# A change to a kernel

A Trainium2 kernel in raw Bass. Each change is traced through the code before it is run; then its result is given, and at the end why.

## The inputs

From the reference program:

~~~python
D_MODEL = 2048
BATCH = 1
SEQ = 256
DEPTH = 1
N_MEM = 256
D_MIX = 2 * D_MODEL
D_SSD = D_MIX // 2
D_SC = D_MIX - D_SSD
SSD_HEADDIM = 64
SSD_HEADS = D_SSD // SSD_HEADDIM
SSD_GROUPS = 4
SSD_STATE = 128
SSD_CONV = 4
SSD_CHUNK = 256
D_XBC = D_SSD + 2 * SSD_GROUPS * SSD_STATE
DT_MIN = 1e-3
DT_MAX = 1e-1
SC_CONV = 3
SC_GROUPS = 16
XA_HEADS = 4
XA_HEADDIM = 128
D_XA = XA_HEADS * XA_HEADDIM
D_FF = ((8 * D_MODEL + 3 * 256 - 1) // (3 * 256)) * 256
NORM_EPS = 1e-5
D_IN_PROJ = D_SSD + D_XBC + SSD_HEADS + 3 * D_SC
IN_SPLITS = [D_SSD,
             D_SSD + D_XBC,
             D_SSD + D_XBC + SSD_HEADS,
             D_SSD + D_XBC + SSD_HEADS + D_SC,
             D_SSD + D_XBC + SSD_HEADS + 2 * D_SC]
D_MIX_2 = D_MODEL
D_POOL = D_MIX_2 // 4
D_HYENA = 3 * D_MIX_2 // 8
D_GMLP = D_MIX_2 - D_POOL - D_HYENA
POOL_WINDOWS = (2, 4, 8, 16)
N_POOL_GROUPS = len(POOL_WINDOWS)
POOL_GROUP_DIM = D_POOL // N_POOL_GROUPS
HYENA_GROUP_DIM = 128
CHUNK = 128
def setup_inputs(seed=0):
    out = dict(first_inputs(seed))
    for name, value in second_inputs(seed + 1).items():
        if name != "x":
            out[name + "_2"] = value
    return out
def setup_inputs(seed=0):
    import zlib
    import numpy as np
    out = dict(_drawn_inputs(seed))
    spreads = {}
    factors = {'ssd_conv_b': 3.171,
     'd_skip': 6.956,
     'ssd_norm': 4.543,
     'sc_norm': 4.616,
     'mem_norm': 8.0,
     'norm_xa': 8.0,
     'norm_ffn': 4.46,
     'pool_b_2': 6.734,
     'hy_short_b_2': 8.0,
     'hy_filt_freq1_2': 8.0,
     'hy_filt_freq2_2': 23.059,
     'gm_ln_g_2': 3.082,
     'gm_ln_b_2': 8.0,
     'ffn_conv_b_2': 5.179,
     'norm_ffn_2': 3.046}
    for name, (base, spread) in spreads.items():
        noise = np.random.default_rng([zlib.crc32(name.encode()), seed]).standard_normal(out[name].shape)
        drawn = base * np.exp(spread * noise) if base else spread * noise
        out[name] = __import__('jax').numpy.asarray(drawn.astype(out[name].dtype))
    for name, factor in factors.items():
        out[name] = (out[name] * factor).astype(out[name].dtype)
    return out
~~~

## The kernel

This version passes the check below. Parts that the changes do not touch are left out, as marked.

~~~python
import concourse.bass as bass
from concourse import mybir
F32 = mybir.dt.float32
F32R = mybir.dt.float32r
ALU = mybir.AluOpType
ACT = mybir.ActivationFunctionType
AX = mybir.AxisListType
D = 2048
FT = 44
UN = 1024
NRAW = 4
NW = 4
AHEAD = 3
SC = 128.0 ** -0.5
PARAMS = [
    ("norm_mix", 16), ("conv_w", 96), ("conv_b", 24), ("ssd_norm", 16), ("d_skip", 16),
    ("sc_w", 48), ("sc_norm", 16), ("mem_norm", 16), ("norm_xa", 16), ("norm_ffn", 16),
    ("norm_final", 16), ("norm_mix_2", 16), ("pool_b", 4), ("pool_scale", 4), ("hy_w", 54),
    ("hy_b", 18), ("hy_skip", 6), ("norm_ffn_2", 16), ("fc_w", 264), ("fc_b", 88),
    ("dt_bias", 1), ("a_log", 1), ("f_b1", 1), ("f_fr1", 1), ("f_b2", 1),
    ("f_fr2", 1), ("rcnt", 64),
]
POFF = {}
# ... lines 24 to 27 left out
NPAR = _o
MAP = {}
# ... lines 30 to 35 left out
NWORDS = _o
class Col:
    def __init__(self, n, kind, i, src, c, groups, X, w, kn, ph, pair):
        self.n, self.kind, self.i, self.src, self.c = n, kind, i, src, c
        self.groups, self.X, self.w, self.kn, self.ph = groups, X, w, kn, ph
        self.pair = n % 2 if pair is None else pair
        self.before = self.behind = None
class Waits:
    def __init__(self, e):
        self.e, self.passed = e, {}
    def wait_ge(self, sem, n):
        if self.passed.get(id(sem), 0) < n:
            self.e.wait_ge(sem, n)
            self.passed[id(sem)] = n
EVAC = ("k", "u", "c", "b", "bc", "xs", "z", "q", "gate", "up", "hv", "hx1", "hx0", "pool", "gu")
CONV = {"c": 3, "bc": 4, "xs": 4, "hv": 3, "hx1": 3, "hx0": 3, "gate2": 3, "up2": 3}
PATTERN = {2: "CCCCCCCC", 3: "CCSSCSSC"}
USUAL = "SCSSCSSC"
NG = 9
NS = 5
def columns():
    cols, units = [], []
    def add(kind, i, src, c, groups, X, ph, w=256, kn=4, pair=None, run=True):
        col = Col(len(cols), kind, i, src, c, list(groups), X, w, kn, ph, pair)
        col.before = ([None] + [d for d in cols if d.pair == col.pair])[-1]
        cols.append(col)
        if run:
            units.extend((col, g) for g in col.groups)
        return col
# ... lines 65 to 102 left out
    def group(q, ph):
        col = add("G", q, "w_gu", q - 2, (), "1", ph, w=512, pair=4, run=False)
        pattern = PATTERN.get(q, USUAL)
        summed = iter(range(pattern.count("S")))
        plain = iter(range(pattern.count("S"), 8))
        for kind in pattern:
            if kind == "S":
                j = next(summed)
                units.extend((col, (part, j)) for part in "bacd")
            else:
                j = next(plain)
                units.extend((col, ("C", k)) for k in (2 * j, 2 * j + 1))
        return col
# ... lines 116 to 129 left out
    def ffn2(ph, wg, wu, wd, after):
        done = 0
        for p in range(FT // 2):
            add("gate", 22 + p, wg, p, range(4), "1", ph)
            add("up", 22 + p, wu, p, range(4), "1", ph)
            while done < 4 and chunks[done][-1] < 2 * p:
                turned("o", chunks[done], wd, ph)
                done += 1
        turned("o", chunks[4], wd, ph)
        turned("on", chunks[5], wd, after)
    def turned(kind, chunk, wd, ph):
        for c in range(4):
            add(kind, c, wd, c, [k // 2 for k in chunk[::2]], "F1", ph, w=512, kn=2, pair=c if c > 1 else None)
    ffn1(2, "w_gate", "w_up", "w_down", 3)
    for kind, base, n in (("hv", 8, 3), ("hx1", 5, 3), ("gv", 14, 0), ("hx0", 2, 3), ("pool", 0, 2), ("gu", 11, 3)):
# ... lines 145 to 156 left out
        col.first, col.last = mine[0], mine[-1]
    return cols, units
COLS, UNITS = columns()
NU = len(UNITS)
def part(u):
    c, g = UNITS[u]
    return g[0] if c.kind == "G" else None
# ... lines 164 to 179 left out
LOADS, SLOT, FREE, NTH = loads()
GROUPS = [c for c in COLS if c.kind == "G"]
def jobs(u):
    c, (what, j) = UNITS[u]
    if what == "C":
        return [("P2", (j, 0), 1), ("P4", (j, 1), 1), ("P3", (j, 0), 0), ("P8", (j, 1), 0)]
    return {"b": [("P3", ("S", 3), 0), ("P2", (2 * j + 1, 0), 1)],
            "a": [("P1", (2 * j, 0), 0)],
            "c": [("P5", ("S", 0), 0), ("P7", ("S", 2), 1)],
            "d": [("P6", ("S", 1), 0), ("P4", (2 * j + 1, 1), 1)]}[what]
U_DEEP = [GROUPS[1].first, [c for c in COLS if c.kind == "rn" and c.ph == 3][0].first]
NDEEP = 3
def ring():
    order, slots, before, last = list(range(NW)), [], [], {}
# ... lines 194 to 204 left out
WSLOT, WBEFORE = ring()
ENDS = {}
# ... lines 207 to 211 left out
def of(kind):
    return [c for c in COLS if c.kind == kind]
def convs(col):
    return CONV.get(col.kind + "2" if col.kind in ("gate", "up") and col.ph == 4 else col.kind, 0)
def tables():
    ev = cv = rt = rd = 0
# ... lines 218 to 221 left out
        if c.kind in EVAC:
# ... lines 223 to 230 left out
        if c.kind in ("o", "on") and c.c < 2:
# ... lines 232 to 238 left out
        if c.kind in ("r", "rn"):
# ... lines 240 to 243 left out
EVN, CVN, RTN, RDN, PREV = tables()
U_OSC = [[c for c in COLS if c.src == "w_osc"][7].last, [c for c in COLS if c.src == "w_osc"][-1].last]
U_OSSD = [c for c in COLS if c.src == "w_ossd"][-1].last
U_X1 = [max(c.last for c in COLS if c.X == "1" and c.ph == ph) for ph in range(5)]
U_O = [c for c in COLS if c.src == "w_o"][-1].last
U_V = of("v")[0].last
U_O0 = [c for c in COLS if c.src == "w_o"][0].first
U_DOWN = [[c for c in COLS if c.src == w] for w in ("w_down", "w_down_2")]
U_SUM = {c.i: max([u for u in range(c.first, c.last) if part(u) == "d"], default=None) for c in GROUPS}
U_OUT2 = [c for c in COLS if c.src == "w_out_2"][-1].last
SSD0 = {}
def slot_reader(f, kt):
    if kt < 16:
        return U_O if f == 0 else U_OUT2
    return [c for c in U_DOWN[f] if c.groups[0] * c.kn <= kt - 16 < (c.groups[-1] + 1) * c.kn][-1].last
def schedule():
    at = {}
    def put(s, piece, i):
        at.setdefault(s, []).append((piece, i))
# ... lines 263 to 267 left out
    step = 0
# ... lines 269 to 279 left out
            put(step, "tc", u)
        if part(u) == "a":
            put(step, "td", u - 1)
    put(GROUPS[0].first + 5, "spill", 0)
    put(GROUPS[0].first + 6, "spill", 1)
    for j in range(NS):
        s = GROUPS[0].first + 6 + 2 * j
        if j:
            put(s, "sb2", j - 1)
        put(s, "sb0", j)
# ... lines 290 to 292 left out
    for c in GROUPS:
# ... lines 294 to 303 left out
        put(e + 2, "gsum3", c)
        put(e + 2, "gsilu1", c)
        put(e + 3, "gprod", c)
        put(e + 4, "gtr", c)
        put(e + 5, "gsplit", c)
    for k, step in enumerate((0, 0, 1, 1, 3, 3, 4, 4, 5, 6, 6, 7)):
        put(step, "xgain", 4 + k)
    for p, step in enumerate((2, 2, 3, 4, 5, 5, 6, 7)):
        put(step, "nsq", (0, p))
    put(8, "nadd", 0)
    put(9, "nmm", 0)
    def root(step, ni, d=(0, 1, 1, 2)):
        put(step, "nfin", ni)
        put(step + d[0], "nroot", ni)
        put(step + d[1], "nfinb", ni)
        put(step + d[2], "nbc", ni)
        put(step + d[3], "ntr", ni)
        put(step + d[3] + 1, "nrs", ni)
    root(10, 0)
    for st in range(2):
# ... lines 324 to 335 left out
        if c.kind in ("gate", "up"):
            es = max(es, U_O + 7 if c.ph == 2 else U_OUT2 + 7)
        if c.kind in EVAC:
# ... lines 339 to 359 left out
        if c.kind in ("bc", "xs"):
# ... lines 361 to 428 left out
        if c.kind in ("o", "on") and c.c < 2:
# ... lines 430 to 480 left out
        if c.kind in ("hv", "hx1", "hx0"):
# ... lines 482 to 522 left out
            put(e + 3, "umul", c)
            put(e + 4, "umulh", c)
    for step in at:
        at[step].sort(key=lambda p: (p[0] not in ("ev", "res", "resn", "ores", "vcopy", "vgelu", "nrs", "nrs2") and p != ("nadd", 0)) + (p[0] == "ssd3"))
    return at
ONE = [(k, 0, m) for k in range(8) for m in range(2)]
EVEN = [(k, i, m) for k in range(4) for i in range(2) for m in range(2)]
HEAD = ([(k, i, m) for m in range(2) for k in range(2) for i in range(2)] + [(2, i, m) for m in range(2) for i in range(2)] +
        EVEN[12:])
TWOS = [(k, i, m) for k in range(4) for m in range(2) for i in range(2)]
OTHER = {"nmm", "nmm2", "ntr", "ntr2", "snt", "bmm", "dt5", "cbm", "ssd0", "ssd3", "sn0", "fz1m", "fz2m", "fhm", "fkm", "ztm", "zfm", "zim",
         "gmm", "pool1", "att0", "att3", "htr", "gtr"}
def unit_orders():
    broken = {s + 1: {piece for piece, i in PLAN[s]} & OTHER for s in STEPS if s >= 0}
    starts = sorted({0, *(s for s, other in broken.items() if other and s < NU),
                     *(u for u in range(1, NU) if UNITS[u - 1][0].src in ("w_v", "w_o", "w_down_2", "w_gv1", "w_gu") and
                       UNITS[u][0].src != UNITS[u - 1][0].src)})
    order = []
    for a, b in zip(starts, starts[1:] + [NU]):
        if broken.get(a, set()) - {"bmm", "fhm"}:
            order += [TWOS if q == 0 else HEAD if q % 4 == 1 else EVEN for q in range(b - a)]
        else:
            order += [HEAD if q % 4 == 0 else EVEN for q in range(b - a)]
    order[0] = EVEN
    return order
PLAN = schedule()
STEPS = sorted(PLAN)
ORDER = unit_orders()
XCH = ((0, 1), (1, 2), (2, 4), (4, 8), (8, 12), (12, 16))
def halves(u):
    return 4 * u + 4 if u < 2 else u + 7
def program(nc, T_):
    guards = []
    def sem(name):
        g = nc.semaphore(name)
        guards.append(g)
        return g.__enter__()
    BASE = (nc.sbuf_base + 31) // 32 * 32
    slab = nc.sbuf_tensor("slab", [128, NWORDS + 8], F32)
    slab.__enter__()
    def at(name, words, dt=F32, base=None):
        return nc.alloc_sbuf_tensor_at(name, [128, words], dt, offset=4 * MAP[base or name] + BASE)
    hT = at("hT", 4096)
    X1 = at("X1", 8192, F32R)
    XG = at("XG", 8192, F32R)
# ... lines 568 to 573 left out
    ones = at("ones", 128)
    gg = at("gg", 16)
    Tt = at("T", 13 * 256)
    Rt = at("R", 6 * 264)
    RS = at("RS", 512)
    A = at("A", 13824)
    XM = at("XM", 13824, F32R, base="A")
    pguards = [nc.psum_tensor(f"ps{i}", [128, 512], F32) for i in range(8)]
# ... lines 582 to 584 left out
    d_part = [sem(f"d_part{i}") for i in range(4)]
    d_par0, d_par, d_ident, d_mask, d_f1, d_f2, d_b2 = (sem("d_" + n) for n in ("par0", "par", "ident", "mask", "f1", "f2", "b2"))
    d_out = [sem(f"d_out{i}") for i in range(3)]
    hi, lo, mm, mm0, mmv = sem("hi"), sem("lo"), sem("mm"), sem("mm0"), sem("mmv")
    evA, evD, evS, cvA, cvV = (sem(n) for n in ("evA", "evD", "evS", "cvA", "cvV"))
    rA, rD, rP = sem("rA"), sem("rD"), sem("rP")
    mh, ml, x1h, x1l = sem("mh"), sem("ml"), sem("x1h"), sem("x1l")
    bsh, bsl, yh, yl, oh, ol, ph, pl, poh, pol, hoh, hol, guh, gul = (sem(n) for n in (
        "bsh", "bsl", "yh", "yl", "oh", "ol", "ph", "pl", "poh", "pol", "hoh", "hol", "guh", "gul"))
    sq, acc, fold, nmm, nsq, nv = (sem(n) for n in ("sq", "acc", "fold", "nmm", "nsq", "nv"))
    sq2, acc2, fold2, nmm2, fA, fv, hA, hP = (sem(n) for n in ("sq2", "acc2", "fold2", "nmm2", "fA", "fv", "hA", "hP"))
    s_ones, s_pad, s_gg, vc = (sem(n) for n in ("ones", "pad", "gg", "vc"))
    d_tok, tsq, nbc, ntr, nrs = [sem(f"d_tok{i}") for i in range(2)], sem("tsq"), sem("nbc"), sem("ntr"), sem("nrs")
    snb, snt, snc = (sem(n) for n in ("snb", "snt", "snc"))
    cG, bG, bsq, bsqV, gn, brA, br = (sem(n) for n in ("cG", "bG", "bsq", "bsqV", "gn", "brA", "br"))
# ... lines 600 to 604 left out
    qk, sm, dv, ex, pt, ptc, pv = (sem(n) for n in ("qk", "sm", "dv", "ex", "pt", "ptc", "pv"))
# ... lines 606 to 611 left out
    htP, htA, og, outA, outV = (sem(n) for n in ("htP", "htA", "og", "outA", "outV"))
    tS, gE, gD, gT, sbA, sbV = ex, sm, dv, qk, pt, ptc
    TS, GE, GD, GT, SBA, SBV = 8, 16, 16, 4, 4, 4
    def gE0(c):
        return GE + sum(3 if U_SUM[d.i] else 2 for d in GROUPS[:c.i - 2])
    def gD0(c):
        return GD + sum(10 if U_SUM[d.i] else 2 for d in GROUPS[:c.i - 2])
    def P(name, i=0, p=128):
        return par[0:p, POFF[name] + i:POFF[name] + i + 1]
    def a_(off, n, p=128):
        return A[0:p, off:off + n]
    def tile(i, n=1):
        return Tt[:, 256 * i:256 * (i + n)]
    def EVb(c, i=0, n=1):
        return tile(2 * (c.n % 2) + i, n)
    def Sb(c, i=0, n=1):
        return tile(4 + 2 * (c.n % 2) + i, n)
    def Rb(c, i):
        k = 2 * (c.n % 2) + i
        return Rt[:, 264 * k:264 * k + 264]
    def hp(q, st):
        return hT[:, 1024 * q + 512 * st:1024 * q + 512 * st + 512]
    def ocol(a, st, n=1):
        return vT[:, 160 + a + st:160 + a + st + n]
    gfin = lambda q: a_(4096 + 512 * q, 512)
    def bank(c, i):
        return banks[2 * c.pair + i]
    def dx(k):
        return d_x[[k < b for a, b in XCH].index(True)]
    def hk(k, n=1):
        return hT[:, k * 256:(k + n) * 256]
    def Xhi(X, k):
        return X[:, k * 512:k * 512 + 256]
    def Xlo(X, k):
        return X[:, k * 512 + 256:k * 512 + 512]
    def rsb(ni):
        i = (ni + 1) % 2
        return RS[:, 256 * i:256 * i + 256]
# ... lines 650 to 654 left out
    def gbank(c, key):
        if c.i == 2:
            gate, up = [d for d in COLS if d.kind in ("gate", "up") and d.ph == 2][-2:]
            return {"P2": bank(gate, 0), "P4": bank(gate, 1), "P3": bank(up, 0), "P8": bank(up, 1)}[key]
        return banks[{"P1": 0, "P6": 1, "P5": 2, "P7": 3, "P2": 4, "P3": 5, "P4": 6, "P8": 7}[key]]
    def tbank(c, m):
        return banks[m if c.i == 2 else 4 + m]
    def source(u):
        r, what = SLOT[u] % NRAW, part(u)
        if what == "c":
            return Tc
        if what == "d":
            return Td
        return raw[:, r * UN + (512 if what == "a" else 0):(r + 1) * UN]
    def slot(low, u):
        r = WSLOT[u]
        if r < NW:
            return (wl if low else wh)[:, r * UN:(r + 1) * UN]
        o = 7168 + UN * (r - NW) + NDEEP * UN * low
        return XM[:, o:o + UN]
    def parted(low, u):
        return slot(low, u)[:, 0:512 if part(u) == "a" else UN]
    spilled = nc.dram_tensor("filters", (128, 4096), F32).ap()
# ... lines 678 to 680 left out
    MORD = (0, 1, 2, 3, 12, 13, 14, 15, 4, 5, 6, 7, 8, 9, 10, 11)
    kT = lambda i: a_(12288 + 256 * i, 256)
    vv = lambda mt: Gf[:, 2048 + 512 * mt:2560 + 512 * mt]
    VC = of("v")[0]
# ... lines 685 to 688 left out
    XS = lambda j: a_(2048 + 256 * (j % 8), 256)
    ZS = lambda j: a_(4096 + 256 * (j % 8), 256)
    BT = lambda g: a_(6144 + 256 * g, 256)
    CT = lambda g: a_(7168 + 256 * g, 256)
# ... lines 693 to 701 left out
    acs_dram = nc.dram_tensor("acs_rows", (16, 512), F32).ap()
# ... lines 703 to 707 left out
    PT = lambda hd: Gf[:, 6144 + 512 * hd:6656 + 512 * hd]
    st_ = lambda hd, st, i: a_(13312 + 16 * hd + 8 * st + i, 1)
    KS = a_(0, 3072).rearrange("p (m c) -> p m c", m=4)
# ... lines 711 to 728 left out
    def norm_of(c):
        return 1 if c.kind == "k" else c.ph + 1 if c.ph else 0
    def kt_in(kt):
        return kt if kt < 8 else kt - 36
    def pl_in(kt):
        if kt < 8:
            return kt
        return 2 * (kt // 4) + kt % 4 // 2 + 4 if kt < FT else kt - FT + 8 + 2 * NG
    def ev_done(c):
        if c.kind == "r":
            return rP, RTN[c.n]
        if c.kind == "rn":
            return (acc2, c.i) if c.i < 7 else (nmm2, 1)
        return evD, EVN[c.n]
    def s_done(c):
        n = 2 * c.i + 2
        if c.kind == "rn":
            return (acc, 7 * c.ph + c.i) if c.i < 7 else (nmm, c.ph + 1)
        return {"c": (cG, n), "b": (bG, n), "bc": (xbc, n), "xs": (xbc, n + 8), "gate": (pr, kt_in(n - 1) + 1), "up": (pl, pl_in(n - 1) + 1),
                "hx1": (zm, n), "pool": (pV, 7 * n), "gu": (gul, n)}[c.kind]
    def xtile(c, k):
        if c.X == "M":
            return XM, k, ml, MORD.index(k) + 1
        if c.X == "1":
            return X1, k, x1l, 16 * c.ph + k + 1
        if c.X == "S":
            return XG, k, bsl, k + 1
        if c.X == "Y":
            return XG, k, yl, k + 1
        if c.X == "O":
            return XG, k, ol, k + 1
        if c.X == "Z":
            return (XG, k, *((pol, k + 1) if k < 4 else (hol, k - 3) if k < 10 else (gul, k - 9)))
        return XG, k % 16, pl, pl_in(FT * int(c.X[1]) + k) + 1
    def ev_out(c, i):
        if c.kind == "k":
            return kT(2 * c.i + i)
        if c.kind == "u":
            return Uo[i]
        if c.kind == "z":
            return ZS(2 * c.i + i)
        if c.kind == "q":
            return qT(2 * c.i + i)
        if c.kind != "c" and convs(c):
            return Rb(c, i)[:, 3:259]
        return Sb(c, i)
    def conv_out(c, i):
        if c.kind == "c":
            return Co[i]
        if c.kind == "hv":
            return zT(2 * c.i + i)
        if c.kind == "hx0":
            return x0(2 * c.i + i)
        return Sb(c, i)
    def conv_of(c, i):
        n = 2 * c.i + i
        return {"c": (1, "sc_w", 16, n, None), "bc": (0, "conv_w", 24, 16 + n, "conv_b"), "xs": (0, "conv_w", 24, n, "conv_b"),
                "hv": (2, "hy_w", 18, 12 + n, "hy_b"), "hx1": (2, "hy_w", 18, 6 + n, "hy_b"), "hx0": (2, "hy_w", 18, n, "hy_b"),
                "gate": (2, "fc_w", 88, n - 44, "fc_b"), "up": (2, "fc_w", 88, n, "fc_b")}[c.kind]
    def col_of(ni, a, n=2):
        return vT[:, 64 + 8 * ni + a:64 + 8 * ni + a + n]
    def col2(a):
        return vT[:, 112 + a:114 + a]
    def cols_sn(g, a):
        return vT[:, 120 + 8 * g + a:122 + 8 * g + a]
    def sbank(g):
        return banks[7 if g == 3 else 6]
    def sn_at(g, n):
        if g < 2:
            return 5 * g + n
        return 9 + g if n == 1 else 11 + 4 * (g - 2) + n
    def nbank(ni):
        return banks[4 if ni in (2, 4, 5) else 6]
    def spread(ni):
        return tile(8 if ni == 0 else 10 if ni == 1 else 9)
    def norm_gain(ph, k):
        if ph == 3:
            return gg[:, k:k + 1]
        return P({1: "norm_xa", 2: "norm_ffn", 4: "norm_ffn_2"}[ph], k)
    def sq_of(ni, p, c):
        if p == 0:
            return tile(8, 2)
        return Sb(c, 0, 2) if c else tile(4 + 2 * (p % 2), 2)
    def no(ni):
        return ni - (ni > 1)
    RN = {c.ph + 1: [d for d in COLS if d.kind == "rn" and d.ph == c.ph] for c in of("rn")}
    MEAN = 1.0 / D
    EPS = [1e-5, 1e-5, 1e-5, 1e-5, 1e-5, 1e-6, 1e-6]
    def sync(e):
        w = Waits(e)
        def load(n):
            src, a, b = LOADS[n]
            r = n % NRAW
            if n >= NRAW:
                u, t = FREE[n - NRAW]
                w.wait_ge(lo, halves(u))
                if t:
                    w.wait_ge(tS, TS + t)
            e.dma_start(raw[:, r * UN:(r + 1) * UN], T_[src][a, b]).then_inc(d_raw[r], 16)
        def loadx(n):
            a, b = XCH[n]
            e.dma_start(hT[:, 256 * a:256 * b], T_["xT"][:, 256 * a:256 * b]).then_inc(d_x[n], 16)
# ... lines 831 to 839 left out
        for s in STEPS:
            for piece, i in PLAN[s]:
# ... lines 842 to 885 left out
                if piece == "gload":
                    w.wait_ge(mm, U_OUT2 + 1)
                    e.dma_start(a_(4096, 2048), T_["gfin"].to_broadcast([128, 2048])).then_inc(d_b2, 16)
                if piece == "bload":
                    w.wait_ge(fl, 6)
                    w.wait_ge(fV, 35)
                    w.wait_ge(mm, U_DOWN[0][-1].last + 1)
                    for dst, name in ((IF, "dftI"), (ws, "gm_ws"), (bs, "gm_bs"), (wp, "pool_w"), (gain2, "gm_gb")):
                        e.dma_start(dst, T_[name]).then_inc(d_b2, 16)
# ... lines 895 to 898 left out
        for st, waits, a, b in ((0, ((outA, 2),), 0, 2), (0, ((outV, 2),), 2, 4), (1, ((outV, 3),), 2, 3), (1, ((outA, 3),), 0, 1),
                                (1, ((outV, 4),), 3, 4)):
# ... lines 901 to 907 left out
    def tensor(e):
        w = Waits(e)
        w.wait_ge(s_ones, 1)
        for n in range(9):
            e.matmul(banks[7][:, 0:128], ones[:, :], ones[:, :], start=True, stop=True)
        def group(u):
            c, (what, j) = UNITS[u]
            w.wait_ge(lo, halves(u))
            for key, (k, h), half in jobs(u):
                b = gbank(c, key)[:, :]
                first, last = ENDS[c.i, key]
                if u == first:
                    if c.i == 2:
                        w.wait_ge(evD, EVN[GROUPS[0].n - (1 if key in ("P3", "P8") else 2)])
                    elif c.i == 3:
                        if key in ("P2", "P3", "P4", "P8"):
                            w.wait_ge(fV, 35)
                            w.wait_ge(fl, 6)
                        else:
                            w.wait_ge(pl, 10)
                    elif key in ("P2", "P3", "P4", "P8"):
                        w.wait_ge(gD, gD0(c) - (2 if U_SUM[c.i - 1] else 0))
                        w.wait_ge(pl, 8 + 2 * (c.i - 2))
                    else:
                        pair = 0 if key in ("P1", "P6") else 1
                        w.wait_ge(rD, RDN[[d for d in COLS if d.kind == "r" and d.n < c.n and d.pair == pair][-1].n])
                if k == "S":
                    w.wait_ge(sbV, SBV + 5 * j + 5)
                    xh, xl = (Sx(j)[:, p + 128 * h:p + 128 * h + 128] for p in (0, 512))
                else:
                    w.wait_ge(x1l, 16 * c.ph + k + 1)
                    xh, xl = (X1[:, 512 * k + p + 128 * h:512 * k + p + 128 * h + 128] for p in (0, 256))
                W1, W2 = (slot(low, u)[:, 512 * half:512 * half + 512] for low in range(2))
                e.matmul(b, xh, W1, start=u == first, stop=False)
                e.matmul(b, xh, W2, start=False, stop=False)
                t = e.matmul(b, xl, W1, start=False, stop=u == last)
            t.then_inc(mm, 1)
        def unit(u, tiles=range(8), halves_=(0, 1)):
            c, g = UNITS[u]
# ... lines 947 to 953 left out
            elif u == c.first and c.before:
                p = c.before
                if p.kind == "v":
                    w.wait_ge(vc, 2 * p.i + 2)
                elif p.kind == "gv":
                    w.wait_ge(vg_s, 2 * p.i + 2)
# ... lines 960 to 966 left out
                else:
                    w.wait_ge(evD, EVN[p.n])
            if u > 1:
                w.wait_ge(lo, halves(u))
            H, L = slot(0, u), slot(1, u)
            st, sp = u == c.first, u == c.last
            if c.src == "w_gv1":
# ... lines 974 to 984 left out
            elif c.w == 512:
# ... lines 986 to 996 left out
                if u == NU - 1 and halves_[-1] == 0:
                    t.then_inc(mm0, 1)
                if u == U_V and halves_[-1] == 0:
                    t.then_inc(mmv, 1)
            elif c.src == "w_o":
                for kk in [k for k in tiles if k < 4]:
                    X, kx, s, n = xtile(c, kk)
# ... lines 1004 to 1010 left out
            else:
                order = ONE if c.w == 128 else ORDER[u]
                for kk, i, low in order:
                    X, kx, s, n = xtile(c, g * c.kn + kk)
                    if u < 2:
                        w.wait_ge(lo, 4 * u + kk + 1)
                    w.wait_ge(s, n)
                    b0 = kk * c.w + 128 * i
# ... lines 1019 to 1024 left out
            if tiles[-1] >= c.kn - 1 and halves_[-1] == 1:
                t.then_inc(mm, 1)
        def values(i, mt):
            w.wait_ge(ptc, i + 1)
            w.wait_ge(vc, mt + 1)
            t = e.matmul(banks[4 + i][:, 0:256], vv(mt)[:, 128 * i:128 * i + 128], PT(i)[:, 256 * mt:256 * mt + 256],
                         start=(mt == 0), stop=(mt == 1))
            if mt:
                t.then_inc(pv, 1)
        def turn(dst, src, n=128, p=128):
            return e.transpose(dst, src, ident[0:p, 0:p])
# ... lines 1036 to 1269 left out
    def scalar(e):
        w = Waits(e)
        def copy(out, in_, scale=1.0):
            return e.activation(out, in_, ACT.Copy, scale=scale)
        e.dma_start(par[:, 0:16], T_["par"][:, 0:16]).then_inc(d_par0, 16)
        w.wait_ge(s_ones, 1)
        copy(a_(11392, 1), ones[:, 0:1])
        for n in range(2):
            a, b = XCH[n]
            e.dma_start(hT[:, 256 * a:256 * b], T_["xT"][:, 256 * a:256 * b]).then_inc(d_x[n], 16)
        for s in STEPS:
            for piece, i in PLAN[s]:
                if piece == "split0":
                    w.wait_ge(*((d_part[min(i, 2)], 16) if i < 4 else (d_raw[1], 16)))
                    copy(wh[:, 256 * i:256 * i + 256], raw[:, 256 * i:256 * i + 256]).then_inc(hi, 1)
                if piece == "split":
                    if part(i) in ("c", "d"):
                        w.wait_ge(tS, TS + 3 * NTH[i] + (1 if part(i) == "c" else 3))
                    else:
                        n, r = SLOT[i], SLOT[i] % NRAW
                        w.wait_ge(d_raw[r], 16 * (n // NRAW + (r > 0)))
                    if WBEFORE[i] is not None:
                        w.wait_ge(mm, WBEFORE[i] + 1)
                    if WSLOT[i] >= NW:
                        w.wait_ge(d_spill, 128)
                    copy(parted(0, i), source(i)).then_inc(hi, 1)
                if piece == "mgain":
                    for k in MORD[i:i + 2]:
                        w.wait_ge(d_part[k // 4], 32 if k < 12 else 16)
# ... lines 1299 to 1305 left out
                if piece == "gain":
                    for n in range(2):
                        k = 2 * i.i + n
                        w.wait_ge(rD, RDN[i.n] - 1 + n)
                        w.wait_ge(mm, U_X1[i.ph - 1] + 1)
                        if i.ph == 3:
                            w.wait_ge(s_gg, 1)
                        copy(Xhi(X1, k), hk(k), norm_gain(i.ph, k)).then_inc(x1h, 1)
                if piece == "tsq":
# ... lines 1315 to 1371 left out
                if piece == "nrs2":
                    w.wait_ge(nmm2, 2)
                    w.wait_ge(evS, EVN[[c for c in COLS if c.src == "w_up"][-1].n])
                    copy(rsb(3), banks[5][:, 256:512]).then_inc(fA, 1)
                if piece == "hscale":
# ... lines 1377 to 1386 left out
                if piece == "osq":
                    for st in range(2):
# ... lines 1389 to 1391 left out
                        else:
                            w.wait_ge(mm, i.last + 1)
                            src = bank(i, st)[:, :]
                        if i.c:
                            w.wait_ge(sq, 39 + 2 * i.c + st)
                        e.activation(tile(8 + 2 * st, 2), src, ACT.Square, accum_out=ocol(2 * i.c, st)).then_inc(sq, 1)
                if piece == "opre":
                    w.wait_ge(s_ones, 1)
                    w.wait_ge(nv, 30)
                    e.activation(vT[:, 8:9], ones[:, 0:1], ACT.Sqrt)
                if piece == "ofin":
                    for st in range(2):
                        w.wait_ge(*((mm, NU) if st else (mm0, 1)))
                        w.wait_ge(sq, 45 + st)
                        e.activation(tile(8 + 2 * st, 2), bank(i, st)[:, :], ACT.Square, accum_out=ocol(6, st)).then_inc(sq, 1)
                        w.wait_ge(sq, 47 + st)
# ... lines 1408 to 1413 left out
                    w.wait_ge(outA, 4)
                    e.dma_start(T_["out"][:, 2560:3072], a_(2560, 512)).then_inc(d_out[2], 16)
                if piece == "vcopy":
                    w.wait_ge(*((mm, U_V + 1) if i else (mmv, 1)))
                    w.wait_ge(nv, 10)
                    copy(vv(i), bank(VC, i)[:, :], col_of(1, 4 + i, 1)).then_inc(vc, 1)
                if piece in ("ev", "res"):
                    w.wait_ge(mm, i.last + 1)
                    if PREV["EV", i.n]:
                        w.wait_ge(*ev_done(PREV["EV", i.n]))
                    for n in range(2):
                        copy(EVb(i, n), bank(i, n)[:, 256:512]).then_inc(evA if piece == "ev" else rA, 1)
                if piece == "conv":
                    for n in range(2):
# ... lines 1428 to 1509 left out
                if piece == "ssd6":
# ... lines 1511 to 1514 left out
                    elif i % 4 == 0:
                        w.wait_ge(nrs, 2)
                    elif i > 1:
                        w.wait_ge(s6, 3 * (i // 4) + i % 4 - 2 if i % 4 > 2 else 3 * (i // 4))
                    else:
                        w.wait_ge(nrs, 2)
                    e.activation(out, XS(i), ACT.Square).then_inc(sS, 1)
                if piece == "sn1":
# ... lines 1523 to 1529 left out
                if piece == "snc":
                    w.wait_ge(snt, i + 1)
                    if i > 1:
                        w.wait_ge(yv, 4 * (i - 1))
                    else:
                        w.wait_ge(s_pad, 1)
                    copy(srs(i), sbank(i)[:, 256:512]).then_inc(snc, 1)
                if piece == "sn2h":
                    g, n = i
                    w.wait_ge(mm, U_OSC[g // 2] + 1)
                    for k in (4 * g + 2 * n, 4 * g + 2 * n + 1):
                        w.wait_ge(yv, k + 1)
# ... lines 1542 to 1550 left out
                if piece == "att6":
                    w.wait_ge(pv, i + 1)
                    w.wait_ge(mm, U_OSSD + 1)
                    copy(Xhi(XG, i), banks[4 + i][:, 0:256]).then_inc(oh, 1)
                if piece == "gsilu":
# ... lines 1556 to 1670 left out
    def vector(e):
        w = Waits(e)
        def tt(out, a, b, op):
            return e.tensor_tensor(out, a, b, op)
        def ts(out, a, s1, s2, op0, op1=None):
            return e.tensor_scalar(out, a, s1, s2, op0, op1) if op1 is not None else e.tensor_scalar(out, a, s1, s2, op0)
        def stt(out, a, s1, b, op0, op1):
            return e.scalar_tensor_tensor(out, a, s1, b, op0, op1)
        for s in STEPS:
            for piece, i in PLAN[s]:
                if piece == "split0":
                    q = slice(256 * i, 256 * i + 256)
                    w.wait_ge(hi, i + 1)
                    tt(wl[:, q], raw[:, q], wh[:, q].bitcast(F32), ALU.subtract).then_inc(lo, 1)
                if piece == "split":
                    w.wait_ge(hi, halves(i))
                    tt(parted(1, i), source(i), parted(0, i).bitcast(F32), ALU.subtract).then_inc(lo, 1)
                if piece == "tc":
                    q, n = NTH[i], SLOT[i + 1]
                    r = n % NRAW * UN
                    for m in (n, n + 1):
                        w.wait_ge(d_raw[m % NRAW], 16 * (m // NRAW + (m % NRAW > 0)))
                    w.wait_ge(d_spill, 128)
                    if q:
                        w.wait_ge(lo, halves([u for u in NTH if NTH[u] == q - 1][2]))
                        w.wait_ge(tS, TS + 3 * q)
                    a, b = (v.rearrange("p (k n) -> p k n", k=2) for v in (Tc, raw[:, r + 512:r + 1536]))
                    tt(a, b, raw[:, r:r + 512].unsqueeze(1).to_broadcast([128, 2, 512]), ALU.subtract).then_inc(tS, 1)
                if piece == "td":
                    q, r = NTH[i], SLOT[i] % NRAW * UN
                    w.wait_ge(tS, TS + 3 * q + 1)
                    if q:
                        w.wait_ge(lo, halves([u for u in NTH if NTH[u] == q - 1][3]))
                    tt(Td[:, 0:512], raw[:, r:r + 512], Tc[:, 0:512], ALU.add).then_inc(tS, 1)
                    w.wait_ge(tS, TS + 3 * q + 2)
                    tt(Td[:, 512:1024], raw[:, r + 512:r + 1024], Td[:, 0:512], ALU.subtract).then_inc(tS, 1)
# ... lines 1707 to 1731 left out
                if piece in ("gsum2", "gsum3"):
                    d = gD0(i)
                    w.wait_ge(mm, i.last + 1)
                    w.wait_ge(gD, d + 4)
                    for buf, key in ((gU, "P2"), (gW, "P4")) if piece == "gsum2" else ((gV_, "P3"), (gX, "P8")):
# ... lines 1737 to 1823 left out
                if piece == "ev":
                    c = i
                    for n in range(2):
# ... lines 1827 to 1838 left out
                        elif c.kind == "q":
                            w.wait_ge(mm, U_OSSD + 1)
                        elif c.kind != "c" and convs(c):
                            if PREV["R", c.n]:
                                w.wait_ge(cvV, CVN[PREV["R", c.n].n])
                            else:
                                w.wait_ge(s_pad, 1)
                        elif c.kind not in ("k", "u") and PREV["S", c.n]:
                            w.wait_ge(*s_done(PREV["S", c.n]))
                        tt(ev_out(c, n), bank(c, n)[:, 0:256], EVb(c, n), ALU.add).then_inc(evD, 1)
                if piece == "evs":
                    c = i
                    for n in range(2):
                        if norm_of(c) == 4:
                            w.wait_ge(fA, 3)
                        else:
                            w.wait_ge(nrs, norm_of(c) + 1)
                        w.wait_ge(evD, EVN[c.n] - 1 + n)
                        tt(ev_out(c, n), ev_out(c, n), rsb(3) if norm_of(c) == 4 else rsb(norm_of(c)), ALU.mult).then_inc(evS, 1)
                if piece in ("conv", "conv2"):
# ... lines 1859 to 1861 left out
                    for t in (2,) if piece == "conv2" else (1,) if late else range(1, taps):
                        for n in range(2):
                            off, wn, nch, ch, bn = conv_of(c, n)
                            w.wait_ge(cvA, 2 * [d.n for d in COLS if convs(d)].index(c.n) + n + 1)
                            if t > 1:
                                w.wait_ge(cvV, CVN[c.n] - 2 * (taps - t) + n - 1)
                            stt(conv_out(c, n), Rb(c, n)[:, off + t:off + t + 256], P(wn, t * nch + ch), conv_out(c, n),
                                ALU.mult, ALU.add).then_inc(cvV, 1)
                if piece == "res":
                    c = i
                    for n in range(2):
# ... lines 1873 to 1883 left out
                        else:
                            if c.ph == 2:
                                w.wait_ge(sbA, SBA + 3 * NS)
                            w.wait_ge(x1l, 16 * c.ph + k + 1)
                            w.wait_ge(sq, 8 * c.ph + k // 2 + 1)
                        tt(hk(k), hk(k), bank(c, n)[:, 0:256], ALU.add).then_inc(rD, 1)
                if piece == "resn":
                    c = i
                    if c.last == NU - 1:
                        for n in range(2):
                            w.wait_ge(*((mm, NU) if n else (mm0, 1)))
                            k = 14 + n
                            w.wait_ge(rP, RTN[PREV["h", c.n, n].n] - 1 + n)
                            for m in range(2):
# ... lines 1898 to 1900 left out
                        continue
                    w.wait_ge(mm, c.last + 1)
                    for m in range(1 if c.src == "w_o" else 2):
                        for n in range(2):
# ... lines 1905 to 2291 left out
    def gpsimd(e):
        w = Waits(e)
        e.memset(ones[:, :], 1.0).then_inc(s_ones, 1)
        e.memset(Rt[:, :], 0.0).then_inc(s_pad, 1)
        def add(out, a, b, op=ALU.add):
            return e.tensor_tensor(out, a, b, op)
        for s in STEPS:
            for piece, i in PLAN[s]:
                if piece == "nsq" and 0 < i[1] < 7:
                    ni, p = i
                    c = RN[ni][p] if ni else None
                    a0 = sq_of(ni, 0, None)
# ... lines 2304 to 2317 left out
                if piece == "hscale":
                    w.wait_ge(hA, i + 1)
                    w.wait_ge(nrs, 5)
                    add(hk(i), hk(i), rsb(4), ALU.mult).then_inc(hP, 1)
                if piece == "cmul":
                    p = PREV["R", i.n]
                    if p:
                        w.wait_ge(cvV, CVN[p.n])
                    else:
                        w.wait_ge(s_pad, 1)
                    for n in range(2):
                        w.wait_ge(evS, EVN[i.n] - 1 + n)
                        add(Rb(i, n)[:, 3:259], Sb(i, n), Uo[n], ALU.mult).then_inc(cG, 1)
                if piece == "bmul":
                    for n in range(2):
                        w.wait_ge(evS, EVN[i.n] - 1 + n)
                        w.wait_ge(cvV, CVN[COLS[i.n - 1].n] - 1 + n)
                        if i.i:
                            w.wait_ge(bsl, 2 * i.i)
# ... lines 2337 to 2379 left out
def kernel(**inputs):
# ... lines 2381 to 2385 left out
    I = {k: np.asarray(v) for k, v in inputs.items()}
    def pack(w, n=256, k=4):
        r, c = w.shape
        return np.ascontiguousarray(w.reshape(r // (128 * k), k, 128, c // n, n).transpose(3, 0, 2, 1, 4)).reshape(
            c // n, r // (128 * k), 128, k * n)
    def cols(v):
        return v.reshape(-1, 128).T
    def taps(w):
        return w.reshape(-1, 128).T
    def pad(v):
        o = np.zeros((128, 1), f)
        o[:v.shape[0], 0] = v
        return o
# ... lines 2399 to 2422 left out
    def fm(x):
        return np.ascontiguousarray(x.T.reshape(-1, 128, 256).transpose(1, 0, 2)).reshape(128, -1)
# ... lines 2425 to 2434 left out
    P = {
# ... lines 2436 to 2444 left out
        "f_b2": pad(np.tile(I["hy_filt_b2_2"][0], 2)), "f_fr2": pad(np.tile(I["hy_filt_freq2_2"][0], 2)),
# ... lines 2446 to 2454 left out
    E, O = ang[0:128], ang[128:256]
    def rows(m, k):
        return np.ascontiguousarray(m.astype(f).reshape(k, 128, -1).transpose(1, 0, 2)).reshape(128, -1)
# ... lines 2458 to 2466 left out
    arr["f_w2"] = np.tile(arr["f_w2"], (1, 2))
# ... lines 2468 to 2473 left out
    T_ = {k: nc.dram_tensor(f"in_{k}", v.shape, mybir.dt.from_np(v.dtype), kind="ExternalInput").ap() for k, v in arr.items()}
    T_["out"] = nc.dram_tensor("out_0", (128, 4096), F32, kind="ExternalOutput").ap()
# ... lines 2476 to 2480 left out
~~~

## The check

Each version is built for the chip and then run in the instruction-level simulator with its race detector on. The run must end, and the outputs must be finite and agree with the reference within bounds. A version can fail by a data race, a semaphore race, a deadlock, NaN or inf, wrong values, a read of memory that it has not written, or a refusal by the build. The simulator fills memory that was never written with NaN and refuses most reads of bytes that still belong to an earlier tile.

## Change 1, to the kernel above

~~~diff
--- before.py
+++ after.py
@@ -49,10 +49,10 @@
             self.passed[id(sem)] = n
 EVAC = ("k", "u", "c", "b", "bc", "xs", "z", "q", "gate", "up", "hv", "hx1", "hx0", "pool", "gu")
 CONV = {"c": 3, "bc": 4, "xs": 4, "hv": 3, "hx1": 3, "hx0": 3, "gate2": 3, "up2": 3}
-PATTERN = {2: "CCCCCCCC", 3: "CCSSCSSC"}
-USUAL = "SCSSCSSC"
+PATTERN = {2: "CCCCCCCC", 3: "CCSCSCSC"}
+USUAL = "SCSCSCSC"
 NG = 9
-NS = 5
+NS = 4
 def columns():
     cols, units = [], []
     def add(kind, i, src, c, groups, X, ph, w=256, kn=4, pair=None, run=True):
@@ -304,8 +304,8 @@
         put(e + 2, "gsum3", c)
         put(e + 2, "gsilu1", c)
         put(e + 3, "gprod", c)
-        put(e + 4, "gtr", c)
-        put(e + 5, "gsplit", c)
+        put(e + 5, "gtr", c)
+        put(e + 6, "gsplit", c)
     for k, step in enumerate((0, 0, 1, 1, 3, 3, 4, 4, 5, 6, 6, 7)):
         put(step, "xgain", 4 + k)
     for p, step in enumerate((2, 2, 3, 4, 5, 5, 6, 7)):
@@ -523,7 +523,8 @@
             put(e + 3, "umul", c)
             put(e + 4, "umulh", c)
     for step in at:
-        at[step].sort(key=lambda p: (p[0] not in ("ev", "res", "resn", "ores", "vcopy", "vgelu", "nrs", "nrs2") and p != ("nadd", 0)) + (p[0] == "ssd3"))
+        at[step].sort(key=lambda p: (p[0] not in ("ev", "res", "resn", "ores", "vcopy", "vgelu", "nrs", "nrs2", "gsum0", "gsum1", "gsum2", "gsum3",
+                                                 "gsilu1", "gprod", "gsplit") and p != ("nadd", 0)) + (p[0] == "ssd3"))
     return at
 ONE = [(k, 0, m) for k in range(8) for m in range(2)]
 EVEN = [(k, i, m) for k in range(4) for i in range(2) for m in range(2)]
@@ -549,8 +550,17 @@
 STEPS = sorted(PLAN)
 ORDER = unit_orders()
 XCH = ((0, 1), (1, 2), (2, 4), (4, 8), (8, 12), (12, 16))
+ADDED = [c.first + k for c in COLS if c.kind == "r" and c.src == "w_down" and len(c.groups) == 2 for k in (1,)]
 def halves(u):
     return 4 * u + 4 if u < 2 else u + 7
+def subtracted(u):
+    return halves(u) - len([k for k in ADDED if k <= u])
+def low_part(w, lo, d_lo, u):
+    if u in ADDED:
+        k = ADDED.index(u)
+        w.wait_ge(d_lo[k % 2], 16 * (k // 2 + 1))
+    else:
+        w.wait_ge(lo, subtracted(u))
 def program(nc, T_):
     guards = []
     def sem(name):
@@ -585,7 +595,7 @@
     d_part = [sem(f"d_part{i}") for i in range(4)]
     d_par0, d_par, d_ident, d_mask, d_f1, d_f2, d_b2 = (sem("d_" + n) for n in ("par0", "par", "ident", "mask", "f1", "f2", "b2"))
     d_out = [sem(f"d_out{i}") for i in range(3)]
-    hi, lo, mm, mm0, mmv = sem("hi"), sem("lo"), sem("mm"), sem("mm0"), sem("mmv")
+    hi, lo, mm, mm0 = sem("hi"), sem("lo"), sem("mm"), sem("mm0")
     evA, evD, evS, cvA, cvV = (sem(n) for n in ("evA", "evD", "evS", "cvA", "cvV"))
     rA, rD, rP = sem("rA"), sem("rD"), sem("rP")
     mh, ml, x1h, x1l = sem("mh"), sem("ml"), sem("x1h"), sem("x1l")
@@ -593,7 +603,7 @@
         "bsh", "bsl", "yh", "yl", "oh", "ol", "ph", "pl", "poh", "pol", "hoh", "hol", "guh", "gul"))
     sq, acc, fold, nmm, nsq, nv = (sem(n) for n in ("sq", "acc", "fold", "nmm", "nsq", "nv"))
     sq2, acc2, fold2, nmm2, fA, fv, hA, hP = (sem(n) for n in ("sq2", "acc2", "fold2", "nmm2", "fA", "fv", "hA", "hP"))
-    s_ones, s_pad, s_gg, vc = (sem(n) for n in ("ones", "pad", "gg", "vc"))
+    s_ones, s_gg, vc = (sem(n) for n in ("ones", "gg", "vc"))
     d_tok, tsq, nbc, ntr, nrs = [sem(f"d_tok{i}") for i in range(2)], sem("tsq"), sem("nbc"), sem("ntr"), sem("nrs")
     snb, snt, snc = (sem(n) for n in ("snb", "snt", "snc"))
     cG, bG, bsq, bsqV, gn, brA, br = (sem(n) for n in ("cG", "bG", "bsq", "bsqV", "gn", "brA", "br"))
@@ -612,6 +622,7 @@
     htP, htA, og, outA, outV = (sem(n) for n in ("htP", "htA", "og", "outA", "outV"))
     tS, gE, gD, gT, sbA, sbV = ex, sm, dv, qk, pt, ptc
     TS, GE, GD, GT, SBA, SBV = 8, 16, 16, 4, 4, 4
+    neg, NEG, d_lo = pv, 4, [sem(f"d_lo{i}") for i in range(2)]
     def gE0(c):
         return GE + sum(3 if U_SUM[d.i] else 2 for d in GROUPS[:c.i - 2])
     def gD0(c):
@@ -821,7 +832,7 @@
             r = n % NRAW
             if n >= NRAW:
                 u, t = FREE[n - NRAW]
-                w.wait_ge(lo, halves(u))
+                low_part(w, lo, d_lo, u)
                 if t:
                     w.wait_ge(tS, TS + t)
             e.dma_start(raw[:, r * UN:(r + 1) * UN], T_[src][a, b]).then_inc(d_raw[r], 16)
@@ -912,7 +923,7 @@
             e.matmul(banks[7][:, 0:128], ones[:, :], ones[:, :], start=True, stop=True)
         def group(u):
             c, (what, j) = UNITS[u]
-            w.wait_ge(lo, halves(u))
+            low_part(w, lo, d_lo, u)
             for key, (k, h), half in jobs(u):
                 b = gbank(c, key)[:, :]
                 first, last = ENDS[c.i, key]
@@ -967,7 +978,7 @@
                 else:
                     w.wait_ge(evD, EVN[p.n])
             if u > 1:
-                w.wait_ge(lo, halves(u))
+                low_part(w, lo, d_lo, u)
             H, L = slot(0, u), slot(1, u)
             st, sp = u == c.first, u == c.last
             if c.src == "w_gv1":
@@ -997,7 +1008,7 @@
                 if u == NU - 1 and halves_[-1] == 0:
                     t.then_inc(mm0, 1)
                 if u == U_V and halves_[-1] == 0:
-                    t.then_inc(mmv, 1)
+                    t.then_inc(mm0, 1)
             elif c.src == "w_o":
                 for kk in [k for k in tiles if k < 4]:
                     X, kx, s, n = xtile(c, kk)
@@ -1292,6 +1303,8 @@
                         w.wait_ge(mm, WBEFORE[i] + 1)
                     if WSLOT[i] >= NW:
                         w.wait_ge(d_spill, 128)
+                    if i in ADDED:
+                        copy(parted(1, i), source(i), -1.0).then_inc(neg, 1)
                     copy(parted(0, i), source(i)).then_inc(hi, 1)
                 if piece == "mgain":
                     for k in MORD[i:i + 2]:
@@ -1401,7 +1414,7 @@
                     e.activation(vT[:, 8:9], ones[:, 0:1], ACT.Sqrt)
                 if piece == "ofin":
                     for st in range(2):
-                        w.wait_ge(*((mm, NU) if st else (mm0, 1)))
+                        w.wait_ge(*((mm, NU) if st else (mm0, 2)))
                         w.wait_ge(sq, 45 + st)
                         e.activation(tile(8 + 2 * st, 2), bank(i, st)[:, :], ACT.Square, accum_out=ocol(6, st)).then_inc(sq, 1)
                         w.wait_ge(sq, 47 + st)
@@ -1414,7 +1427,7 @@
                     w.wait_ge(outA, 4)
                     e.dma_start(T_["out"][:, 2560:3072], a_(2560, 512)).then_inc(d_out[2], 16)
                 if piece == "vcopy":
-                    w.wait_ge(*((mm, U_V + 1) if i else (mmv, 1)))
+                    w.wait_ge(*((mm, U_V + 1) if i else (mm0, 1)))
                     w.wait_ge(nv, 10)
                     copy(vv(i), bank(VC, i)[:, :], col_of(1, 4 + i, 1)).then_inc(vc, 1)
                 if piece in ("ev", "res"):
@@ -1532,7 +1545,7 @@
                     if i > 1:
                         w.wait_ge(yv, 4 * (i - 1))
                     else:
-                        w.wait_ge(s_pad, 1)
+                        w.wait_ge(s_ones, 2)
                     copy(srs(i), sbank(i)[:, 256:512]).then_inc(snc, 1)
                 if piece == "sn2h":
                     g, n = i
@@ -1682,7 +1695,7 @@
                     q = slice(256 * i, 256 * i + 256)
                     w.wait_ge(hi, i + 1)
                     tt(wl[:, q], raw[:, q], wh[:, q].bitcast(F32), ALU.subtract).then_inc(lo, 1)
-                if piece == "split":
+                if piece == "split" and i not in ADDED:
                     w.wait_ge(hi, halves(i))
                     tt(parted(1, i), source(i), parted(0, i).bitcast(F32), ALU.subtract).then_inc(lo, 1)
                 if piece == "tc":
@@ -1692,7 +1705,7 @@
                         w.wait_ge(d_raw[m % NRAW], 16 * (m // NRAW + (m % NRAW > 0)))
                     w.wait_ge(d_spill, 128)
                     if q:
-                        w.wait_ge(lo, halves([u for u in NTH if NTH[u] == q - 1][2]))
+                        w.wait_ge(lo, subtracted([u for u in NTH if NTH[u] == q - 1][2]))
                         w.wait_ge(tS, TS + 3 * q)
                     a, b = (v.rearrange("p (k n) -> p k n", k=2) for v in (Tc, raw[:, r + 512:r + 1536]))
                     tt(a, b, raw[:, r:r + 512].unsqueeze(1).to_broadcast([128, 2, 512]), ALU.subtract).then_inc(tS, 1)
@@ -1700,7 +1713,7 @@
                     q, r = NTH[i], SLOT[i] % NRAW * UN
                     w.wait_ge(tS, TS + 3 * q + 1)
                     if q:
-                        w.wait_ge(lo, halves([u for u in NTH if NTH[u] == q - 1][3]))
+                        w.wait_ge(lo, subtracted([u for u in NTH if NTH[u] == q - 1][3]))
                     tt(Td[:, 0:512], raw[:, r:r + 512], Tc[:, 0:512], ALU.add).then_inc(tS, 1)
                     w.wait_ge(tS, TS + 3 * q + 2)
                     tt(Td[:, 512:1024], raw[:, r + 512:r + 1024], Td[:, 0:512], ALU.subtract).then_inc(tS, 1)
@@ -1842,7 +1855,7 @@
                             if PREV["R", c.n]:
                                 w.wait_ge(cvV, CVN[PREV["R", c.n].n])
                             else:
-                                w.wait_ge(s_pad, 1)
+                                w.wait_ge(s_ones, 2)
                         elif c.kind not in ("k", "u") and PREV["S", c.n]:
                             w.wait_ge(*s_done(PREV["S", c.n]))
                         tt(ev_out(c, n), bank(c, n)[:, 0:256], EVb(c, n), ALU.add).then_inc(evD, 1)
@@ -1891,7 +1904,7 @@
                     c = i
                     if c.last == NU - 1:
                         for n in range(2):
-                            w.wait_ge(*((mm, NU) if n else (mm0, 1)))
+                            w.wait_ge(*((mm, NU) if n else (mm0, 2)))
                             k = 14 + n
                             w.wait_ge(rP, RTN[PREV["h", c.n, n].n] - 1 + n)
                             for m in range(2):
@@ -2292,11 +2305,17 @@
     def gpsimd(e):
         w = Waits(e)
         e.memset(ones[:, :], 1.0).then_inc(s_ones, 1)
-        e.memset(Rt[:, :], 0.0).then_inc(s_pad, 1)
+        e.memset(Rt[:, :], 0.0).then_inc(s_ones, 1)
         def add(out, a, b, op=ALU.add):
             return e.tensor_tensor(out, a, b, op)
         for s in STEPS:
             for piece, i in PLAN[s]:
+                if piece == "split" and i in ADDED:
+                    k = ADDED.index(i)
+                    w.wait_ge(neg, NEG + k + 1)
+                    if k > 1:
+                        w.wait_ge(d_lo[k % 2], 16 * (k // 2))
+                    e.dma_start(parted(1, i).bitcast(F32), source(i), accum_op=ALU.add).then_inc(d_lo[k % 2], 16)
                 if piece == "nsq" and 0 < i[1] < 7:
                     ni, p = i
                     c = RN[ni][p] if ni else None
@@ -2324,7 +2343,7 @@
                     if p:
                         w.wait_ge(cvV, CVN[p.n])
                     else:
-                        w.wait_ge(s_pad, 1)
+                        w.wait_ge(s_ones, 2)
                     for n in range(2):
                         w.wait_ge(evS, EVN[i.n] - 1 + n)
                         add(Rb(i, n)[:, 3:259], Sb(i, n), Uo[n], ALU.mult).then_inc(cG, 1)
~~~

### Trace

1. The diff, hunk by hunk.
- `PATTERN[3]`, `USUAL` and `NS` change: four summed jobs instead of five, which touches `Sx(j)`, Tc/Td, `tS`, `sbA` and `sbV`.
- `gtr` and `gsplit` move one step later. The sort puts the `gsum*`, `gsilu1`, `gprod` and `gsplit` pieces among the early ones.
- `ADDED`, `subtracted` and `low_part` are new. `ADDED` is unit `c.first + 1` of each `r` column of `w_down` with two groups.
- `mmv` is folded into `mm0`, and `s_pad` into `s_ones`. `neg` is an alias of `pv` with base 4, and two `d_lo` semaphores are new.
- The sync loads, tensor `group` and tensor `unit` wait through `low_part`.
- Scalar gets `copy(parted(1, i), source(i), -1.0)` with an increment of `neg`, before the copy that increments `hi`.
- Vector skips its subtraction for `ADDED`, and tc/td wait on `subtracted`.
- Gpsimd gets an accumulating DMA from raw into the low slot.

2. Patterns. Is every tile pair still covered once? `USUAL = "SCSCSCSC"` has S four times, j = 0..3, and C has j = 4..7, so k = 8..15. `PATTERN[3] = "CCSCSCSC"` has S three times, j = 0..2, and C has j = 3..7. The largest summed j is 3. With `NS = 4` the `sb` pieces make j = 0..3, and the wait `SBV + 5*j + 5` reaches SBV+20 at j = 3, which is the last of four sets of five. `SBA + 3 * NS` follows the constant. The last S sits at index 6 in the old and new forms of both strings, so `U_SUM` keeps its place in the group. Coverage holds.

3. Later `gtr`. Does a following group wait for something that the tensor queue has behind it? The next group's P2 first job waits `pl, 8 + 2*(c.i-2)`, which needs the earlier group's `gsplit` at e+6 and `gtr` at e+5. For groups apart from 2 to 3, the printed wait on the last `r` column shows `r` columns between groups. For group 3, P1 waits `pl, 10`, and what stands between groups 2 and 3 is in left-out `ffn1`. No cycle shows.

4. Folded semaphores. `mm0`: unit U_V increments it to 1 and unit NU-1 to 2. Both come from the tensor queue, and the waits are 1 in `vcopy` and 2 in `ofin` and `resn`. `s_ones`: the two Pool memsets give 1 and 2. Readers of `ones` wait for 1, the first writers into `Rt` for 2. Both increments come from one queue in order. The count of semaphores is unchanged: two removed, two added.

5. `neg = pv`, `NEG = 4`. `values` increments `pv` once for each head at mt = 1, four in all. Scalar's `att6` waits `pv, i + 1`, so scalar itself has passed 4 before any `w_down` split. The first `neg` increment gives 5, and gpsimd waits `NEG + 0 + 1` = 5. That is consistent.

6. Counts on `lo`. `halves(2)` = 9: eight increments from units 0 and 1, then one. With the first ADDED unit called A, `lo` after unit A-1 is A+6. Unit A adds none, and `subtracted(A+1)` = A+8-1 = A+7, which is the value after unit A+1's increment. `hi` still gets one increment per unit, so vector's `w.wait_ge(hi, halves(i))` is right. These counts hold.

7. The new DMA. Its arithmetic is -hi + w = lo, correct in value. The Trainium skill, in its DMA page, says that accumulation during DMA belongs to the GpSimd queue, and both sides are F32 in SBUF, so it is legal there. Source order: the `neg` copy waited for `d_raw[r]`, so raw has landed. The destination was waited free by `mm, WBEFORE[i] + 1`. `d_lo[k % 2]` waits `16 * (k // 2)` before its reuse, so increments of two transfers never mix: k = 0 gives 16, k = 2 waits 16 and gives 32. The tensor wait for k = 2 is `16 * (2 // 2 + 1)` = 32. The low half is ordered.

8. What about the high half of an ADDED unit? The scalar lines are, in order:
`copy(parted(1, i), source(i), -1.0).then_inc(neg, 1)`
`copy(parted(0, i), source(i)).then_inc(hi, 1)`
Of these two increments gpsimd waits only for `neg, NEG + k + 1` before it issues the DMA, which increments `d_lo`. `neg` fires when the first copy completes; the second copy may not have run. Tensor at unit A calls `low_part`, which for `u in ADDED` waits only `d_lo[k % 2]`, then reads `H, L = slot(0, u), slot(1, u)`. The chain neg → DMA → d_lo does not contain the `hi` increment. In the old code `lo` implied `hi`, since vector waited `hi` before it subtracted. That link is gone.

9. Is another wait of the tensor queue carrying `hi` for unit A? Unit A-1 waits `lo, subtracted(A-1)`, which vouches for `hi` up to A-1. Unit A-1 is `c.first` and waits for an earlier column's evacuation. That column may have ended only a few units earlier, and vector's split of A+1, whose `hi` wait is the first on vector to cover unit A's, may come after its evacuation. The placement of splits is in left-out lines, so this is an estimate. The X waits (`pl` through `xtile`) concern products made from gate and up columns, which are not tied to this split. Parts of `unit` are left out, but no printed wait names `hi` on the tensor queue.

10. Same question for the raw slot. The second copy reads `source(i)`, a raw slot. Sync's `load(n)` overwrites it after `low_part(w, lo, d_lo, u)` for the unit in `FREE[n - NRAW]`. Where that unit is in ADDED, only `d_lo` is waited, and the second copy's read is again not in the chain. The incoming transfer is not ordered after it. `loads` is left out, but a `w_down` unit of 1024 words with a plain split frees its own slot by the pattern of the old wait `lo, halves(u)`.

11. Would timing hide it? The second copy lasts about a microsecond and the DMA has a fixed cost of about two, so the read would normally come after the write and the numbers would be right. The ordering by the `d_lo` chain is still missing, and the race detector judges accesses that nothing orders.

12. Weighing. Patterns, counts, folded semaphores and the DMA's own operands close. The fault found is that `d_lo` does not carry the high-half write on scalar to the tensor read of `wh` (or the deep slot) at the first ADDED unit, nor the matching read of raw to the next load. Both orders are missing in every schedule unless a left-out wait covers the second copy. Values would likely stay right, so the expected first failure is a data race.

Verdict before the run: it fails with a data race (chance of passing: 27 in 100).

### Result

The version failed with a data race.

~~~text
RaceCondition: Single-core race (core 0)
WRITE(raw_53) without proper synchronization with prior op READ(raw_53) which is Activation instruction #949, but this WRITE is only synchronized with Activation instructions through #948. The current op is SDMA packets on HWDGE queue of SP (qSPDynamicHW) engines 0,1,2,3,4,5,6,7,8,9,10,11,12,13,14,15 (#385 on engine 0).
Prior Instruction I-25821 : ACT Activation out=[dt.float32r@XM_64_set+9216:[[13824, 128], [1, 1024]]] in=[dt.float32@raw_53_set+3072:[[4096, 128], [1, 1024]], 0, 1, 0] func=ActivationFunctionType.Copy  update:S[hi]++1
Current Instruction I-820 :  SP DMACopy wait:S[d_lo0]>=16 out=[dt.float32@raw_53_set+3072:[[4096, 128], [1, 1024]]] in=[dt.float32@in_w_down_set+3014656:[[1024, 128], [1, 1024]]] queue=qSPDynamicHW mode=Copy oob_is_err=True cce_op=AluOpType.bypass single_packet=False ant_dge_precooked=True  update:S[d_raw3]+=16
~~~

## Trying a fix

Step 10 found this: Activation #949 is the `hi` copy reading `raw_53` at +3072; SP's load behind `d_lo0`>=16 covers only #948, the `neg` copy. Putting the `neg` copy second closes this and brings step 8's high-half write into the `d_lo` chain, without another wait.

~~~diff
--- before.py
+++ after.py
@@ -1304,7 +1304,7 @@
                     if WSLOT[i] >= NW:
                         w.wait_ge(d_spill, 128)
+                    copy(parted(0, i), source(i)).then_inc(hi, 1)
                     if i in ADDED:
                         copy(parted(1, i), source(i), -1.0).then_inc(neg, 1)
-                    copy(parted(0, i), source(i)).then_inc(hi, 1)
                 if piece == "mgain":
                     for k in MORD[i:i + 2]:
~~~

`neg` now belongs to the later of the two Activation copies, so neg, the accumulating DMA and `d_lo` carry both reads of raw and the high-half write to SP and to the tensor queue. Each unit still gives one `hi`, and `neg` and `d_lo` keep their counts. No wait is added and none stands between the two copies, so no new cycle arises. A later fault hidden behind this stop, in `gtr` or the summed groups, remains the main risk. Chance of passing: 82 in 100.

The patched version passed the check.

The pass confirms that both Activation copies now stand before `neg`, so `d_lo` orders the next load and the low half's users after them; the patched version was not run on a chip. The patch cures the fault and adds no wait. The try's "one `hi`" for each unit holds from unit 2 on: units 0 and 1 give four each through `split0`, which the patch leaves alone. It gives up one overlap: the accumulating DMA can no longer be issued while the high copy runs. The tensor pair was not tested alone, nor were the change's other hunks.

## Why change 1 failed

A semaphore orders a later access only behind what its chain of waits covers. The chain from `neg` through the DMA to `d_lo` covered the first copy and not the one issued after it. Before the change, `lo` came from vector's subtraction, which had waited `hi`, and so it vouched for the high copy as well.

On a chip the order rests on timing alone: the DMA's fixed cost of about 2 µs, by the Trainium skill's DMA page, usually outlasts a copy of 1024 elements, about 1 µs by the ScalarE rate. Harm is possible but not shown. The deciding rule, that a wait orders a later access only behind the accesses it covers, comes from the message and the code.

The trace in hindsight. Step 8 decided it by finding that the chain through `d_lo` omits `hi`; step 10 named the very pair that the message reports. Step 12 put the tensor read of the high half first; the run met the raw slot first, and no run shows whether the tensor pair is also reported.

Step 9 rested on left-out split placement and called itself an estimate. Step 10 relied on `FREE` from left-out `loads`; the message settles that an `ADDED` unit does free a slot. Step 2's statement that `U_SUM` keeps its place holds by pattern index and counted from the group's end; each group from 3 on is two units shorter, so counted from the group's start it falls two units earlier. Step 3's doubt about a cycle at the later `gtr` is settled by the patched version, which keeps that move and passes.

To carry over. When a wait moves from one semaphore to another, list every access that the old semaphore vouched for through its producer's waits, here the other half's write and the shared source's read included. Then check that each access on the list that a consumer depends on is still ordered before it, by the new semaphore's chain or by another wait.
